# A change to a kernel

A Trainium2 kernel in raw Bass. Each change is traced through the code before it is run; then its result is given, and at the end why.

## The inputs

From the reference program:

~~~python
D_MODEL = 1024
BATCH = 1
SEQ = 512
DEPTH = 1
NSA_HEADS = 8
NSA_KV_GROUPS = 2
NSA_HEAD_DIM = 64
CMP_BLOCK = 32
CMP_STRIDE = 16
CMP_HIDDEN = 128
SEL_BLOCK = 64
SEL_TOPK = 8
WINDOW = 512
Q_BLOCK = 128
GLA_HEADS = 4
GLA_DK = 64
GLA_DV = 128
GLA_CHUNK = 64
GLA_LOWRANK = 16
GLA_TAU = 16.0
D_FF = 2816
EPS = 1e-6
NEG_INF = -1e30
FORCE = 1e9
NSA_Q_W = NSA_HEADS * NSA_HEAD_DIM
NSA_KV_W = NSA_KV_GROUPS * NSA_HEAD_DIM
GLA_K_W = GLA_HEADS * GLA_DK
GLA_V_W = GLA_HEADS * GLA_DV
D_MIX = NSA_Q_W + GLA_V_W
IN_SPLITS = (NSA_Q_W, NSA_KV_W, NSA_KV_W, NSA_KV_W, NSA_KV_W, NSA_KV_W, NSA_KV_W, NSA_HEADS * 3, GLA_K_W, GLA_K_W, GLA_V_W, GLA_V_W, GLA_LOWRANK)
D_IN_PROJ = sum(IN_SPLITS)
D_POOL = D_MODEL
POOL_GROUPS = 4
POOL_GROUP_DIM = D_POOL // POOL_GROUPS
POOL_WINDOWS = (2, 4, 8, 16)
D_MLSTM = D_MODEL
MLSTM_HEADS = 4
HEAD_DIM = D_MLSTM // MLSTM_HEADS
N_DIRS = 2
CONV_WIDTH = 5
CHUNK = 128
N_BRANCHES = 2
NEG_INIT = -1e30
_drawn_inputs = setup_inputs
def setup_inputs(seed=0):
    out = dict(first_inputs(seed))
    for name, value in second_inputs(seed + 1).items():
        if name != "x":
            out[name + "_2"] = value
    return out
def setup_inputs(seed=0):
    import zlib
    import numpy as np
    out = dict(_drawn_inputs(seed))
    spreads = {}
    factors = {'ffn1_norm': 3.915,
     'nsa_pe_k': 64.0,
     'nsa_pe_v': 32.961,
     'gla_norm': 21.793,
     'ffn2_norm': 5.996,
     'conv_qk_b_2': 8.0,
     'b_igate_2': 51.494,
     'nsa_w1_k': 5.354,
     'nsa_w2_k': 5.082}
    for name, (base, spread) in spreads.items():
        noise = np.random.default_rng([zlib.crc32(name.encode()), seed]).standard_normal(out[name].shape)
        drawn = base * np.exp(spread * noise) if base else spread * noise
        out[name] = __import__('jax').numpy.asarray(drawn.astype(out[name].dtype))
    for name, factor in factors.items():
        out[name] = (out[name] * factor).astype(out[name].dtype)
    return out
~~~

## The kernel

This version passes the check below. Parts that the changes do not touch are left out, as marked.

~~~python
from contextlib import ExitStack
import concourse.bass as bass
import numpy as np
from concourse import mybir
F32 = mybir.dt.float32
F32R = mybir.dt.float32r
I32 = mybir.dt.int32
ALU = mybir.AluOpType
ACT = mybir.ActivationFunctionType
AX = mybir.AxisListType
P = 128
T = 512
D = 1024
DC = D // P
TT = T // P
FF = 2816
FT = FF // P
EPS = 1e-6
NEG = -1e30
NH, NG, DH = 8, 2, 64
HPG = NH // NG
# ... lines 22 to 24 left out
GH, GDK, GDV, GC = 4, 64, 128, 64
LOWR = 16
MH, MD, MC = 4, 256, 128
NCH = T // MC
VW = MD + 1
# ... lines 30 to 32 left out
MT_KC, MT_VC, MT_GATE, MT_GK, MT_GQ, MT_Q, MT_VS, MT_VW, MT_KS, MT_KW, MT_GR, MT_GV = (
    0, 1, 2, 3, 5, 7, 11, 12, 13, 14, 15, 19)
MTILES = 23
def kept(t):
    return t if t < MT_Q else t - HPG
RING = 3
POOL_ADDS = 4
PV_BANK = 4
HALF_BANK, ADD_BANK = 5, 7
O_AT = 2 * P
GO_BANKS = (6, 7, 5, 6)
LIN_SLOTS = 3
# ... lines 45 to 65 left out
for _name, _width in (("ident", P), ("ones", P), ("eps", 1), ("one", 1), ("dist", T), ("keep", T),
                      ("gmask", P), ("cvalid", TT * NC32), ("slope", NH), ("upper", P), ("lower", P),
# ... lines 68 to 71 left out
FIRST_CONST = CONSTS["dist"][0]
PARAMS = {}
_at = 0
for _name, _width in (("g_ffn1", DC), ("g_mix", DC), ("g_ffn2", DC), ("g_final", DC), ("g_pre", DC),
                      ("g_post", DC), ("b_a", 2), ("g_gla", 1), ("pool_scale", DC), ("conv_w", 16 * CONV),
                      ("conv_b", 16), ("g_mlstm", DC), ("b_merge", 2 * DC), ("b_if", 1), ("pe", 32),
                      ("w2", 2 * DH), ("w_a2", GH * GDK)):
# ... lines 79 to 83 left out
        self.engine, self.sem, self.n, self.offset = engine, sem, 0, 0
# ... lines 85 to 93 left out
def build(nc, dram, out):
    with ExitStack() as ctx:
        def sb(name, shape, dt=F32, scope=ctx):
            return scope.enter_context(nc.sbuf_tensor(name, shape, dt))
        def sem(name):
            return ctx.enter_context(nc.semaphore(name))
        ps = ctx.enter_context(nc.psum_tensor("ps", [P, 8, T], F32))
# ... lines 101 to 112 left out
        g_col = sb("g_col", [P, GH * TT])
# ... lines 114 to 116 left out
        def c_(name):
            at, width = CONSTS[name]
            return const[:, at:at + width]
# ... lines 120 to 122 left out
        ident, ones = c_("ident"), c_("ones")
# ... lines 124 to 134 left out
        queries = sb("queries", [P, HPG, T], F32, own)
        own.close()
        o_hi = sb("o_hi", [P, HPG, T], F32R, mixer)
# ... lines 138 to 140 left out
        o_lo = sb("o_lo", [P, HPG, T], F32R, mixer)
# ... lines 142 to 144 left out
        pc_t = sb("pc_t", [P, NH, T], F32, mixer)
        third_t = pc_t[:, 4:4 + NG, :]
        gel_four, pc_t = pc_t[:, NG, 0:NG * HPG * NC32].rearrange("p (g n) -> p g n", g=NG), pc_t[:, 0:NG, :]
        own = ExitStack()
        gtmp = sb("gtmp", [P, 8, T], F32, own)
        own.close()
# ... lines 151 to 157 stand in the diff
        gel = sb("gel", [P, 2, NG * NC32], F32, mixer)
        kc_t = sb("kc_t", [P, NC32], F32, mixer)
# ... lines 160 to 165 stand in the diff
        state = sb("state", [P, 2, 2, GDV], F32, mixer)
        mixer.close()
        second = ExitStack()
        n_hi = sb("n_hi", [P, DC, T], F32R, second)
        n_lo = sb("n_lo", [P, DC, T], F32R, second)
# ... lines 171 to 206 left out
        prob = scr[:, 0:2 * RING, :]
# ... lines 208 to 213 left out
        o_tok = proj[:, kept(MT_GV):kept(MT_GV) + GH, :]
        square_junk = scr[:, 2 * RING, :]
        gated_v = proj[:, kept(MT_GR):kept(MT_GR) + GH, :]
# ... lines 217 to 235 left out
        bias_done = sem("bias_done")
        score_ready, neg_done, exp_done = sem("score_ready"), sem("neg_done"), sem("exp_done")
        prob_done, turn_ready, prob_t_done = sem("prob_done"), sem("turn_ready"), sem("prob_t_done")
        pv_done, oc_done = sem("pv_done"), sem("oc_done")
        o_hi_done, o_lo_done = sem("o_hi_done"), sem("o_lo_done")
        z_ready, gln_done, b_done, eb_done = sem("z_ready"), sem("gln_done"), sem("b_done"), sem("eb_done")
        kst_diff, kst_exp, kst_done = sem("kst_diff"), sem("kst_exp"), sem("kst_done")
        kst_turned, gv_turned = sem("kst_turned"), sem("gv_turned")
# ... lines 244 to 251 stand in the diff
        w_hi_done, w_lo_done = sem("w_hi_done"), sem("w_lo_done")
        unit_done = sem("unit_done")
        small_in = sem("small_in")
        x_in = [sem(f"x_in{c}") for c in range(DC // 2)]
        sq_done = sem("sq_done")
# ... lines 257 to 275 left out
        BATCH_PARTS = [((0, 3),), ((0, 0), (0, 2)), ((0, 1), (1, 1)), ((1, 0), (1, 2)), ((1, 3),)]
        PER_J = len(BATCH_PARTS)
        NBATCH = HPG * PER_J
        def parts_of(n):
            at, found = 0, []
            for i, (b, qt) in enumerate(BATCH_PARTS[n % PER_J]):
                w = (qt + 1) * P
                found.append((i, b, qt, at, w))
                at += w
            assert at == T
            return n // PER_J, found
        def parts_before(n):
            return sum(len(BATCH_PARTS[k % PER_J]) for k in range(n))
        def column(n, i, g):
            return 4 * (n % RING) + 2 * i + g
        HEADS_OF = [(h, h // 2, h % 2) for h in range(GH)]
# ... lines 292 to 337 left out
        NM_BANKS, IN_BANKS = (7, 3), (4, 5)
# ... lines 339 to 378 left out
        def _(pool):
# ... lines 380 to 383 left out
            def tails(first, end):
                if first % 2:
                    tail(first, 1)
                    first += 1
                with pool.Fori(first // 2, end // 2) as i:
                    for slot in range(2):
                        tail(2 * i + slot, slot)
# ... lines 391 to 397 stand in the diff
                nc.gpsimd.tensor_tensor(own, own, g_col[:, tt * GH:(tt + 1) * GH].unsqueeze(2).to_broadcast([P, GH, GDV]), ALU.mult
                                        ).then_inc(go_scaled, 1)
            for h in range(GH):
                pool.wait_ge(go_hi, h + 1)
                nc.gpsimd.tensor_tensor(h_lo[:, 4 + h, :], gated_v[:, h, :], h_hi[:, 4 + h, :].bitcast(F32), ALU.subtract
                                        ).then_inc(go_lo, 1)
            tails(U_MIXOUT + 2, NUNITS)
            for n in range(POOL_ADDS):
                pool.wait_ge(sum_done, n + 1)
                nc.gpsimd.tensor_tensor(sum_piece(n), sum_piece(n), x_piece(n), ALU.add).then_inc(x_out_pool, 1)
        @block.tensor
        def _(pe):
# ... lines 410 to 478 left out
            def ffn(u0, n, norm_of):
                def pair(i, first=False):
                    for f in range(2):
                        pe.wait_ge(hid_done, FT * n + 2 * i + f + 1)
                        for m in range(2):
# ... lines 484 to 492 left out
                            elif first and (f, m) == (1, 0):
# ... lines 494 to 532 left out
            def project():
                for u in range(MTILES):
# ... lines 535 to 539 left out
                    elif u == 2:
                        row_of_roots(1)
                    elif u == 3:
                        decay_arguments()
                    elif u == 4:
                        turn_gates()
                    elif u == 6:
                        compress(0)
                    elif u == 7:
                        compress(1)
                    elif u == 10:
                        compressed_heads()
                    elif u == 11:
                        turn_state_keys()
                    elif u == 12:
                        compressed_scores()
                    elif u == 13:
                        turn_values()
                    elif u == 17:
                        turn_compressed()
                    elif u == 20:
# ... lines 561 to 564 left out
                    elif u == 21:
                        scores(1)
                        turn_linear_values(1)
            def decay_arguments():
                pe.wait_ge(proj_done, 2 + MT_GATE + 1)
                r = slice(32, 32 + LOWR)
# ... lines 571 to 573 left out
            def turn_gates():
                for tt in range(TT):
                    at = slice(tt * P, (tt + 1) * P)
# ... lines 577 to 604 left out
            def compressed_scores():
                pe.wait_ge(proj_done, 2 + MT_Q + HPG)
# ... lines 607 to 637 left out
            def scores(n):
                j, parts = parts_of(n)
                for i, b, qt, at, w in parts:
                    for g in range(NG):
                        r = slice(g * DH, (g + 1) * DH)
                        if n >= 1 and i == 0:
                            pe.wait_ge(neg_done, 2 * parts_before(n) - 1 + g)
# ... lines 645 to 647 left out
            def attention():
                def turn(n):
                    for g in range(NG):
                        pe.wait_ge(prob_done, 2 * parts_before(n + 1) - 1 + g)
# ... lines 652 to 657 left out
                def values(n):
                    j, parts = parts_of(n)
# ... lines 660 to 677 left out
                def linear_scores(tt):
                    tok = slice(tt * P, (tt + 1) * P)
                    if tt == 0:
                        pe.wait_ge(gv_copied, GH)
                    else:
                        pe.wait_ge(o_copied, tt)
# ... lines 684 to 705 left out
                def linear_inter(n):
                    if n:
# ... lines 708 to 714 left out
                        mm.then_inc(a_used, 1)
                def linear_turn(tt):
                    pe.wait_ge(go_scaled, tt + 1)
# ... lines 718 to 964 left out
            to_stream(U_MIXOUT, 2, Joined(o_hi, h_hi), Joined(o_lo, h_lo),
                      lambda k: (o_lo_done, k + 2) if k < HPG else (go_lo, k - HPG + 1))
# ... lines 967 to 980 left out
        def _(act):
# ... lines 982 to 986 left out
            def load_root():
                nc.scalar.activation(spare[:, :], c_("one"), ACT.Sqrt)
            def load_exponential():
                nc.scalar.activation(spare[:, :], c_("one"), ACT.Exp)
            def squares(n, lo, hi):
                for c in range(lo, hi):
# ... lines 993 to 996 left out
                    nc.scalar.activation(scr[:, c, :], x[:, c, :], ACT.Square).then_inc(sq_done, 1)
            def raw_head(n, c, gain):
# ... lines 999 to 1002 left out
                nc.scalar.activation(h_hi[:, c, :], x[:, c, :], ACT.Copy, scale=weight(gain, c)).then_inc(raw_hi_done, 1)
            def root(n):
                act.wait_ge(ssq_done, n + 1)
                nc.scalar.activation(r_col[:, :], ps[:, 0, 0:TT], ACT.Sqrt, scale=1.0 / D, bias=c_("eps")).then_inc(rms_done, 1)
# ... lines 1007 to 1009 left out
            def root_of_both():
                act.wait_ge(ssq_done, 4)
                nc.scalar.activation(x_col[:, :], ps[:, 5, 0:TT], ACT.Sqrt, scale=1.0 / D, bias=c_("eps")).then_inc(rms_done, 1)
                act.wait_ge(mean_done, 1)
                nc.scalar.activation(r_col[:, :], g_col[:, 0:TT], ACT.Sqrt, scale=1.0 / D, bias=c_("eps")).then_inc(rms_done, 1)
# ... lines 1015 to 1057 left out
            def project():
# ... lines 1059 to 1061 left out
                def take(u):
# ... lines 1063 to 1065 left out
                    elif u == 2:
                        root_row(1)
                    elif MT_GR < u <= MT_GR + GH:
# ... lines 1069 to 1072 left out
                for u in range(MTILES):
# ... lines 1074 to 1076 left out
                    elif u == 4:
                        decay_arguments()
                    elif u == 5:
                        logarithms()
                    elif u in (6, 7):
                        decays(u - 6)
                    elif u == 8:
# ... lines 1084 to 1086 left out
                    elif u == 9:
# ... lines 1088 to 1092 left out
                        for g in range(NG):
                            own = gel[:, 1, g * NCMP:g * NCMP + NC32].unsqueeze(1).to_broadcast([P, HPG, NC32])
                            nc.scalar.activation(gel_four[:, g, :].rearrange("p (j n) -> p j n", j=HPG), own, ACT.Copy
                                                 ).then_inc(gel_done, 1)
                    elif u == 14:
# ... lines 1098 to 1100 left out
                    elif u == 18:
                        act.wait_ge(cmp_pe, 6)
                        nc.scalar.activation(pc_t[:, 1, :], ps[:, 5, :], ACT.Copy).then_inc(pct_done[1], 1)
                    elif u == 20:
                        load_exponential()
                        exponent(0)
                    elif u == 21:
# ... lines 1108 to 1110 left out
            def linear_values(h):
                act.wait_ge(gv_turned, h + 1)
                nc.scalar.activation(gv_tok[:, :, h * GDV:(h + 1) * GDV],
# ... lines 1114 to 1122 left out
            def decay_arguments():
                for m in range(2):
                    act.wait_ge(z_ready, m + 1)
                    nc.scalar.activation(gtmp[:, 4 * m, :], ps[:, 6 + m, :], ACT.Identity, bias=p_("b_a", m, m + 1))
                    link(nc.scalar.activation(gtmp[:, 4 * m + 1, :], ps[:, 6 + m, :], ACT.Abs, bias=p_("b_a", m, m + 1)))
            def logarithms():
                for m in range(2):
                    link(nc.scalar.activation(gtmp[:, 4 * m + 2, :], gtmp[:, 4 * m + 1, :], ACT.Exp, scale=-1.0))
                for m in range(2):
                    nc.scalar.activation(gtmp[:, 4 * m + 1, :], gtmp[:, 4 * m + 2, :], ACT.Ln, bias=c_("one")
                                         ).then_inc(gln_done, 1)
            def decays(m):
                b = gtmp[:, 4 * m + 3, :]
                act.wait_ge(b_done, m + 1)
                nc.scalar.activation(decay[:, m, :], b, ACT.Exp, scale=1.0 / 16).then_inc(eb_done, 1)
                nc.scalar.activation(gtmp[:, 4 * m + 1, :], b, ACT.Exp, scale=-1.0 / 16).then_inc(eb_done, 1)
                act.wait_ge(kst_diff, m + 1)
                nc.scalar.activation(gtmp[:, 4 * m + 2, :], gtmp[:, 4 * m + 2, :], ACT.Exp,
                                     scale=1.0 / 16).then_inc(kst_exp, 1)
            def exponent(n):
                for i, b, qt, at, w in parts_of(n)[1]:
                    for g in range(NG):
                        own, col = prob[:, 2 * (n % RING) + g, at:at + w], column(n, i, g)
                        act.wait_ge(neg_done, 2 * (parts_before(n) + i) + g + 1)
                        nc.scalar.activation(own, own, ACT.Exp, scale=-1.0, bias=nmax[:, col:col + 1],
                                             accum_out=psum_l[:, col:col + 1]).then_inc(exp_done, 1)
            def attention():
                def copy(n):
                    if n >= 3:
                        act.wait_ge(pv_done, n - 2)
                    for g in range(NG):
                        act.wait_ge(turn_ready, 2 * n + g + 1)
                        nc.scalar.activation(turned(n, g), ps[:, 2 + g, :], ACT.Copy).then_inc(prob_t_done, 1)
                def head_of(j):
# ... lines 1157 to 1171 stand in the diff
                for n in range(NBATCH):
                    if n == 0:
                        linear_values(2)
# ... lines 1175 to 1187 stand in the diff
                load_root()
                for h in range(2, GH):
                    linear_head(h)
                head_of(HPG - 1)
            def to_stream(u0, n, gain):
                for c in range(DC - 1):
                    head(unit(u0 + c + 2))
                    if c < HPG:
# ... lines 1196 to 1198 left out
                for c in range(HPG, DC):
# ... lines 1200 to 1202 left out
            def take_values(half):
                act.wait_ge(unit_done, U_VALUES[half] + V_UNITS)
                for tt in range(TT):
                    nc.scalar.activation(values_out_of(tt, half), ps[:, tt, :].rearrange("p (h d) -> p h d", h=2), ACT.Copy,
                                         scale=r_col[:, tt:tt + 1]).then_inc(values_out, 1)
# ... lines 1208 to 1230 left out
            def scale_x(c):
                nc.scalar.activation(x[:, c, :], x[:, c, :], ACT.Copy, scale=p_("g_final", c, c + 1)).then_inc(xg_done, 1)
            def gate_logarithms():
                act.wait_ge(gates_out, 1)
                z, bif = rows_of[3], p_("b_if")
                nc.scalar.activation(rows_of[0], z, ACT.Identity, bias=bif)
                link(nc.scalar.activation(rows_of[1], z, ACT.Abs, bias=bif))
                link(nc.scalar.activation(rows_of[2], rows_of[1], ACT.Exp, scale=-1.0))
                nc.scalar.activation(rows_of[1], rows_of[2], ACT.Ln, bias=c_("one")).then_inc(row_l, 1)
# ... lines 1240 to 1248 left out
            def mlstm(h, units=True, core=True):
# ... lines 1250 to 1255 left out
                def activate(j):
# ... lines 1257 to 1261 left out
                    nc.scalar.activation(qk[:, j, :], scr[:, 2 + j % 2, :], ACT.Silu, bias=p_("conv_b")[:, src]
                                         ).then_inc(qk_done, 1)
                def centre(j):
# ... lines 1265 to 1268 left out
                    nc.scalar.activation(scr[:, 2 + j % 2, :], ps[:, head_bank(j, core), :], ACT.Copy,
                                         scale=p_("conv_w")[:, bass.ds(at, 1)])
                def project(j):
# ... lines 1272 to 1277 left out
                    elif j < 6:
# ... lines 1279 to 1286 left out
                def squared():
                    act.wait_ge(num_done, 8 * p + 8)
                    act.wait_ge(num_ready, 8 * p + 8)
                    for c in range(NCH):
                        nc.scalar.activation(sq_junk[:, c, :], h_tok[:, c, :], ACT.Square, accum_out=ssq[:, c:c + 1]
                                             ).then_inc(hsq_done, 1)
                def root():
                    act.wait_ge(hsq_done, NCH * p + NCH)
                    nc.scalar.activation(r_col[:, :], ssq[:, :], ACT.Sqrt, scale=1.0 / MD, bias=c_("eps")
# ... lines 1296 to 1302 left out
                for j in range(HEAD_UNITS + 1):
# ... lines 1304 to 1312 left out
                    for i in () if units else GATE_B_AT_ACT[j]:
# ... lines 1314 to 1317 left out
                        nc.scalar.activation(merged[:, i, :], ps[:, i % 2, :], ACT.Sigmoid,
                                             bias=p_("b_merge", DC + i, DC + i + 1)).then_inc(ev_done, 1)
# ... lines 1320 to 1323 left out
            def merge_a():
                with act.Fori(0, DC // 2) as i:
                    for j in range(2):
# ... lines 1327 to 1329 left out
                        nc.scalar.activation(gate[:, j, :], ps[:, 4 + 2 * j, :], ACT.Sigmoid,
                                             bias=p_("b_merge")[:, bass.ds(2 * i + j, 1)]).then_inc(mg_sig, 1)
# ... lines 1332 to 1335 left out
            def pooled():
# ... lines 1337 to 1341 left out
                for j in range(DC):
# ... lines 1343 to 1352 left out
                    for tt in range(TT):
                        at = slice(tt * P, (tt + 1) * P)
                        ins = nc.scalar.activation(x[:, j, at], ps[:, 4 + j % 4, at], ACT.Copy, scale=x_col[:, tt:tt + 1])
                    ins.then_inc(xt_done, 1)
# ... lines 1357 to 1368 left out
            def output():
# ... lines 1370 to 1372 left out
                for tt in range(TT - 1):
                    act.wait_ge(out_done, tt + 1)
                    nc.scalar.activation(merged[:, 2 * (tt % 2):2 * (tt % 2) + 2, :], ps[:, 2 * tt:2 * tt + 2, :], ACT.Square,
                                         accum_out=g_col[:, tt:tt + 1]).then_inc(osq_done, 1)
# ... lines 1377 to 1379 left out
                for half in range(2):
                    act.wait_ge(out_done, TT + half)
                    nc.scalar.activation(merged[:, 2 + half, :], ps[:, 2 * TT - 2 + half, :], ACT.Square,
                                         accum_out=g_col[:, TT - 1 + half:TT + half]).then_inc(osq_done, 1)
                    act.wait_ge(osq_done, TT + half)
                    if half == 0:
                        nc.scalar.activation(g_col[:, TT - 1:TT], g_col[:, TT - 1:TT], ACT.Identity, scale=1.0 / D,
                                             bias=c_("eps")).then_inc(half_done, 1)
# ... lines 1388 to 1398 left out
            for c in range(DC):
# ... lines 1400 to 1403 left out
                elif c == 6:
# ... lines 1405 to 1425 left out
        def _(dve):
# ... lines 1427 to 1431 left out
            def add_square(n, c):
                dve.wait_ge(sq_done, DC * n + c + 1)
                if n == 3:
                    if c == 1:
                        chain.link(nc.vector.tensor_scalar(r_row[:, :], scr[:, 0, :], g_square[:, 0:1], None, ALU.mult))
                    chain.link(nc.vector.scalar_tensor_tensor(r_row[:, :], scr[:, c, :], g_square[:, c:c + 1], r_row[:, :],
                                                              ALU.mult, ALU.add))
                ins = nc.vector.tensor_tensor(scr[:, 0, :], scr[:, 0, :], scr[:, c, :], ALU.add)
                if c < DC - 1:
                    chain.link(ins)
                else:
                    ins.then_inc(sqsum_done, 1)
            def inverse(n):
                dve.wait_ge(rms_done, n + 1)
                nc.vector.reciprocal(r_col[:, :], r_col[:, :]).then_inc(rstd_done, 1)
            def inverse_of_both():
                dve.wait_ge(rms_done, 4)
                mean = g_col[:, 0:TT]
                chain.link(nc.vector.reciprocal(x_col[:, :], x_col[:, :]))
# ... lines 1451 to 1453 left out
                chain.link(nc.vector.reciprocal(r_col[:, :], r_col[:, :]))
                nc.vector.tensor_tensor(r_col[:, :], r_col[:, :], x_col[:, :], ALU.mult).then_inc(rstd_done, 1)
            def ffn(u0, n, norm_of, gain):
# ... lines 1457 to 1476 left out
                for half in range(2):
                    for d in range(4 * half, 4 * half + 4):
# ... lines 1479 to 1482 left out
                        nc.vector.scalar_tensor_tensor(x[:, d, :], ps[:, d, :], 0.5, x[:, d, :],
                                                       ALU.mult, ALU.add).then_inc(x_done, 1)
# ... lines 1485 to 1490 left out
            def take(first, end):
                for u in range(first, end):
                    dve.wait_ge(unit_done, U_PROJ + u + 1)
                    if MT_GQ <= u < MT_Q + HPG:
                        dst = queries[:, u - MT_Q, :] if u >= MT_Q else tile_(u)
                        ins = nc.vector.scalar_tensor_tensor(dst, ps[:, project_bank(u), :], DH ** -0.5, r_row[:, :],
                                                             ALU.mult, ALU.mult)
                    else:
                        ins = nc.vector.tensor_tensor(tile_(u), ps[:, project_bank(u), :], r_row[:, :], ALU.mult)
                    ins.then_inc(proj_done, 1)
            def beside_projections():
# ... lines 1502 to 1509 left out
                for s in range(2):
                    for half in range(2):
                        r = slice(half * DH, (half + 1) * DH)
                        for part in range(2):
# ... lines 1514 to 1516 left out
                            ins = nc.vector.tensor_tensor(rows[r, s, part * 8:part * 8 + 8, :, :], src,
                                                          pos.to_broadcast([DH, 8, NG, NCMP]), ALU.add)
                    ins.then_inc(rows_done, 1)
                take(5, 7)
                for m in range(2):
# ... lines 1522 to 1524 left out
                    nc.vector.tensor_tensor_scan(s[3], c_("keep"), s[2], 0.0, ALU.mult, ALU.add).then_inc(b_done, 1)
# ... lines 1526 to 1556 left out
                for g in range(NG):
                    hs = slice(g * HPG, (g + 1) * HPG)
                    psc = ps[:, 6 + g, :].rearrange("p (q h n) -> p q h n", q=TT, h=HPG)
                    ins = nc.vector.tensor_tensor(c_score[:, :, hs, :], psc, cb[:, :, hs, :], ALU.add)
                chain.link(ins)
# ... lines 1562 to 1564 left out
                chain.link(nc.vector.tensor_reduce(c_max[:, :], sc3, AX.X, ALU.max))
                nc.vector.tensor_tensor(sc3, sc3, rep_(c_max[:, :]), ALU.subtract).then_inc(cexp_ready, 1)
# ... lines 1567 to 1574 left out
                chain.link(nc.vector.tensor_reduce(c_sum[:, :], sc3, AX.X, ALU.add))
                chain.link(nc.vector.reciprocal(c_max[:, :], c_sum[:, :]))
                g0 = gate_tok[:, :, :].rearrange("p q (h b) -> p (q h) b", b=3)[:, :, 0]
                chain.link(nc.vector.tensor_tensor(c_sum[:, :], c_max[:, :], g0, ALU.mult))
                valid = c_("cvalid").rearrange("p (q n) -> p q n", q=TT).unsqueeze(2).to_broadcast([P, TT, NH, NC32])
                chain.link(nc.vector.tensor_tensor(c_score, c_score, valid, ALU.mult))
                nc.vector.tensor_tensor(sc3, sc3, rep_(c_sum[:, :]), ALU.mult).then_inc(cprob_done, 1)
                take(15, 19)
                dve.wait_ge(cmp_pe, 5)
                nc.vector.tensor_copy(pc_t[:, 0, :], ps[:, 4, :]).then_inc(pct_done[0], 1)
                take(19, 21)
                biases(0)
# ... lines 1587 to 1601 stand in the diff
                            dve.wait_ge(score_ready, 2 * parts_before(n + 1) - 1 + g)
# ... lines 1603 to 1609 stand in the diff
                    j, parts = parts_of(n)
                    sums = psum_l[:, column(n, 0, 0):column(n, 0, 0) + 2 * len(parts)]
                    dve.wait_ge(exp_done, 2 * parts_before(n + 1))
                    nc.vector.reciprocal(sums, sums).then_inc(rl_done, 1)
                    dve.wait_ge(rl_done, n + 1)
                    for i, b, qt, at, w in parts:
                        for g in range(NG):
                            h, col = j + HPG * g, column(n, i, g)
                            own = prob[:, 2 * (n % RING) + g, at:at + w]
                            nc.vector.tensor_scalar(own, own, psum_l[:, col:col + 1],
                                                    gate_tok[:, qt, 3 * h + b + 1:3 * h + b + 2], ALU.mult, ALU.mult
# ... lines 1621 to 1625 left out
                def linear_mask(tt):
# ... lines 1627 to 1629 left out
                    nc.vector.copy_predicated(intra[:, :, :, :],
                                              c_("gmask").bitcast(I32).unsqueeze(1).unsqueeze(1).to_broadcast([P, 2, 2, P]),
                                              ps[:, HALF_BANK:HALF_BANK + 2, 0:O_AT].rearrange("p e (m t) -> p e m t", m=2)).then_inc(a_done, 1)
                def linear_state(n):
# ... lines 1634 to 1636 left out
                    if n >= 2:
                        dve.wait_ge(a_used, n - 1)
                    for m in range(2):
                        at = n % 2 * 2 * GDV + m * GDV
                        new, add = state[:, m, (n + 1) % 2, :], ps[:, ADD_BANK, at:at + GDV]
                        if n == 0:
                            ins = nc.vector.tensor_copy(new, add)
                        else:
                            end = n * GC + GC - 1
                            ins = nc.vector.scalar_tensor_tensor(new, state[:, m, n % 2, :], decay[:, m, end:end + 1], add,
# ... lines 1647 to 1653 stand in the diff
                    dve.wait_ge(go_turned, tt + 1)
                    dve.wait_ge(gr_done, GH)
                    own = gated_v[:, :, tt * P:(tt + 1) * P]
                    nc.vector.scalar_tensor_tensor(own, ps[:, GO_BANKS[tt], :].rearrange("p (h t) -> p h t", h=GH), p_("g_gla"), own,
                                                   ALU.mult, ALU.mult).then_inc(go_done, 1)
                def linear(n):
                    tt, step = (n - 1) // LIN_SLOTS, (n - 1) % LIN_SLOTS
                    if 1 <= n <= TT * LIN_SLOTS:
                        if step == 0:
                            linear_mask(tt)
                        elif step == 1:
                            if tt:
                                linear_state(2 * tt - 1)
# ... lines 1667 to 1675 stand in the diff
                for n in range(NBATCH):
                    finish(n)
                    if n == 0:
                        take(22, 23)
# ... lines 1680 to 1688 stand in the diff
                for c in range(DC):
                    dve.wait_ge(unit_done, u0 + c + 1)
                    nc.vector.tensor_tensor(x[:, c, :], ps[:, 2 + c % 2, :], x[:, c, :], ALU.add).then_inc(x_done, 1)
                    if c < HPG:
                        raw_tail(n, c, gain)
                    if 1 <= c < DC - 1:
                        add_square(n, c)
                for c in range(HPG, DC):
# ... lines 1697 to 1722 left out
            def gates():
                fwd, bwd = slice(0, 32), slice(32, 64)
# ... lines 1725 to 1730 left out
                nc.vector.tensor_tensor_scan(b[fwd], keep[fwd], lf[fwd], 0.0, ALU.mult, ALU.add)
                chain.link(nc.vector.tensor_tensor_scan(b[bwd, ::-1], keep[bwd, ::-1], lf[bwd, ::-1], 0.0,
                                                        ALU.mult, ALU.add))
                chain.link(nc.vector.tensor_tensor(a[0:64], z[0:64], b[0:64], ALU.subtract))
                nc.vector.tensor_tensor_scan(cm[fwd], reset[fwd], a[fwd], NEG, ALU.add, ALU.max)
                chain.link(nc.vector.tensor_tensor_scan(cm[bwd, ::-1], reset[bwd, ::-1], a[bwd, ::-1], NEG,
                                                        ALU.add, ALU.max))
            def row_ends():
                fwd, bwd = slice(0, 32), slice(32, 64)
# ... lines 1740 to 1745 left out
                for s in range(NCH):
                    one = slice(s, s + 1)
                    chain.link(nc.vector.tensor_tensor(ma[:, one], cl[:, one], mb[:, one], ALU.max))
                    if s + 1 < NCH:
                        chain.link(nc.vector.tensor_tensor(mb[:, s + 1:s + 2], bl[:, one], ma[:, one], ALU.add))
# ... lines 1751 to 1755 left out
                for r in (fwd, bwd):
                    ins = nc.vector.tensor_tensor(chunks(raw_m, r), chunks(cm, r), spread(mb, r), ALU.max)
                chain.link(ins)
# ... lines 1759 to 1761 left out
                chain.link(nc.vector.tensor_tensor(raw_f, b[0:64], raw_m, ALU.add))
# ... lines 1763 to 1774 left out
            def mlstm(h, units=True, core=True):
                p = h - 1
                def convolve(j):
# ... lines 1778 to 1780 left out
                    for k in (0, 1, 3, 4):
                        tap, w = qk_pad[:, j % 2, k:k + T], p_("conv_w")[:, bass.ds(at + k, 1)]
                        ins = nc.vector.scalar_tensor_tensor(acc, tap, w, acc, ALU.mult, ALU.add)
                        if k < CONV - 1:
                            chain.link(ins)
                    ins.then_inc(conv_done, 1)
# ... lines 1787 to 1797 left out
                def keys():
                    for d in range(2):
                        ins = nc.vector.tensor_tensor(sel[:, d, :], ident[:, bass.ds(p + 32 * d, 1)].to_broadcast([P, P]),
                                                      ident[:, bass.ds(p + 32 * d + 64, 1)].to_broadcast([P, P]), ALU.add)
                    ins.then_inc(sel_done, 1)
# ... lines 1803 to 1809 left out
                def decays(d):
                    dve.wait_ge(nm_ready, 2 * p + d + 1)
                    for c in range(NCH):
                        at = slice(c * MC, (c + 1) * MC)
                        ins = nc.vector.scalar_tensor_tensor(d_mat[:, d, at], ps[:, NM_BANKS[d], at], a_tok[:, c, bass.ds(p + 32 * d, 1)],
                                                             c_(("upper", "lower")[d]), ALU.add, ALU.add)
                    ins.then_inc(dlog_done, 1)
                    dve.wait_ge(in_ready, 2 * p + d + 1)
                    for e in range(2):
                        ins = nc.vector.scalar_tensor_tensor(q_sc[:, d, e, :], qk[:, e, :], MD ** -0.5, ps[:, IN_BANKS[d], :],
                                                             ALU.mult, ALU.mult)
                    ins.then_inc(qs_done, 1)
# ... lines 1822 to 1827 left out
                def step(n):
                    s, d = STEPS[n]
                    c = chunk_of(s, d)
                    if s < NCH - 1:
# ... lines 1832 to 1835 left out
                        for e in range(2):
                            new, add = c_state[:, d, e, :], ps[:, add_bank(n) + e, 0:VW]
                            if s == 0:
                                ins = nc.vector.tensor_copy(new, add)
                            else:
                                at = bass.ds(p * NCH + d * MH * NCH + s, 1)
                                ins = nc.vector.scalar_tensor_tensor(new, new, keep_bc[:, at], add, ALU.mult, ALU.add)
                        ins.then_inc(c_done, 1)
# ... lines 1844 to 1847 left out
                    chain.link(nc.vector.reciprocal(den[:, d:d + 1], den[:, d:d + 1]))
# ... lines 1849 to 1851 left out
                    else:
                        nc.vector.scalar_tensor_tensor(h_tok[:, c, :], num, rden, h_tok[:, c, :], ALU.mult, ALU.add
                                                       ).then_inc(num_done, 1)
                def roots():
                    dve.wait_ge(hrms_done, p + 1)
                    nc.vector.reciprocal(r_col[:, :], r_col[:, :]).then_inc(hrstd_done, 1)
# ... lines 1858 to 1875 left out
                def run(needed, *parts):
                    for part, *arg in parts if needed else ():
# ... lines 1878 to 1905 left out
            def merge_a():
                with dve.Fori(0, DC // 2) as i:
                    chain.enter(i, 2)
                    for j in range(2):
# ... lines 1910 to 1914 left out
                        nc.vector.tensor_tensor(m, m, gate[:, j, :], ALU.add).then_inc(mg_done, 1)
# ... lines 1916 to 2000 left out
def constants():
    c = np.zeros((P, CONST_COLS), np.float32)
    def put(name, value):
        at, width = CONSTS[name]
# ... lines 2005 to 2010 left out
    dist = p[:, None] - (np.arange(T)[None, :] - (T - P))
# ... lines 2012 to 2078 left out
        at, width = PARAMS[name]
# ... lines 2080 to 2117 left out
~~~

## The check

Each version is built for the chip and then run in the instruction-level simulator with its race detector on. The run must end, and the outputs must be finite and agree with the reference within bounds. A version can fail by a data race, a semaphore race, a deadlock, NaN or inf, wrong values, a read of memory that it has not written, or a refusal by the build. The simulator fills memory that was never written with NaN and refuses most reads of bytes that still belong to an earlier tile.

## Change 1, to the kernel above

~~~diff
--- before.py
+++ after.py
@@ -151,7 +151,7 @@
         prob_t = sb("prob_t", [P, 4, T], F32, mixer)
         bias = sb("bias", [P, NG, T], F32, mixer)
         beyond = sb("beyond", [P, 2, T], F32, mixer)
-        nmax, psum_l = beyond[:, 0, 0:4 * RING], beyond[:, 1, 0:4 * RING]
+        biases_of = [bias, beyond]
         proj = sb("proj", [P, MTILES - HPG, T], F32, mixer)
         v_tok = sb("v_tok", [P, TT, 2, NG * DH], F32, mixer)
         gate_tok = sb("gate_tok", [P, TT, 3 * NH], F32, mixer)
@@ -160,6 +160,7 @@
         vc_tok = sb("vc_tok", [P, NG, DH], F32, mixer)
         c_max = sb("c_max", [P, TT * NH], F32, mixer)
         c_sum = sb("c_sum", [P, TT * NH], F32, mixer)
+        nmax, psum_l = c_max[:, 0:4 * RING], c_sum[:, 0:4 * RING]
         decay = sb("decay", [P, 2, T], F32, mixer)
         gv_tok = sb("gv_tok", [P, TT, GH * GDV], F32, mixer)
         intra = sb("intra", [P, 2, 2, P], F32, mixer)
@@ -244,8 +245,9 @@
         kst_copied, gv_copied = sem("kst_copied"), sem("gv_copied")
         a_ready, a_done, a_used, i_used = sem("a_ready"), sem("a_done"), sem("a_used"), sem("i_used")
         add_ready, state_done = sem("add_ready"), sem("state_done")
-        gsq_done, grms_done = sem("gsq_done"), sem("grms_done")
-        grstd_done, o_copied, go_scaled = sem("grstd_done"), sem("o_copied"), sem("go_scaled")
+        gsq_done, mean_sq = sem("gsq_done"), sem("mean_sq")
+        root_bits, root_step = sem("root_bits"), sem("root_step")
+        o_copied, go_scaled = sem("o_copied"), sem("go_scaled")
         rl_done = sem("rl_done")
         go_turned, go_done, go_hi, go_lo = sem("go_turned"), sem("go_done"), sem("go_hi"), sem("go_lo")
         raw_full = [sem("raw_full0"), sem("raw_full1")]
@@ -391,7 +393,21 @@
                 if end % 2:
                     tail(end - 1, 0)
             tails(U_FFN1, U_MIXOUT + 2)
-            pool.wait_ge(grstd_done, 1)
+            v, t, y = c_sum[:, 16:32], c_max[:, 16:32], g_col[:, :]
+            pool.wait_ge(gsq_done, GH * TT)
+            nc.gpsimd.tensor_scalar(v, y, 1.0 / GDV, EPS, ALU.mult, ALU.add).then_inc(mean_sq, 1)
+            pool.wait_ge(root_bits, 1)
+            nc.gpsimd.tensor_scalar(y, y, 2.0 ** -65 / 1.48, None, ALU.mult).then_inc(root_step, 1)
+            for n in range(3):
+                pool.wait_ge(root_step, 4 * n + 1)
+                nc.gpsimd.tensor_tensor(t, y, y, ALU.mult).then_inc(root_step, 1)
+                pool.wait_ge(root_step, 4 * n + 2)
+                nc.gpsimd.tensor_tensor(t, t, v, ALU.mult).then_inc(root_step, 1)
+                pool.wait_ge(root_step, 4 * n + 3)
+                nc.gpsimd.tensor_scalar(t, t, -0.5, 1.5, ALU.mult, ALU.add).then_inc(root_step, 1)
+                pool.wait_ge(root_step, 4 * n + 4)
+                nc.gpsimd.tensor_tensor(y, y, t, ALU.mult).then_inc(root_step, 1)
+            pool.wait_ge(root_step, 13)
             for tt in range(TT):
                 own = o_tok[:, tt, :].rearrange("p (h d) -> p h d", h=GH)
                 pool.wait_ge(o_copied, tt + 1)
@@ -1157,15 +1173,11 @@
                     act.wait_ge(oc_done, j + 1)
                     nc.scalar.activation(o_hi[:, j, :], ps[:, PV_BANK, :], ACT.Copy).then_inc(o_hi_done, 1)
                 def linear_squares(tt):
-                    act.wait_ge(a_used, 2 * tt + 1)
-                    for h, m, half in HEADS_OF:
-                        k, at = 2 * half + m, O_AT + m * P
-                        nc.scalar.activation(square_junk[:, k * P:(k + 1) * P], ps[:, HALF_BANK + half, at:at + P], ACT.Square,
+                    act.wait_ge(o_copied, tt + 1)
+                    for k in range(GH):
+                        at = slice(k * P, (k + 1) * P)
+                        nc.scalar.activation(square_junk[:, at], o_tok[:, tt, at], ACT.Square,
                                              accum_out=g_col[:, tt * GH + k:tt * GH + k + 1]).then_inc(gsq_done, 1)
-                def linear_root():
-                    act.wait_ge(gsq_done, GH * TT)
-                    nc.scalar.activation(g_col[:, :], g_col[:, :], ACT.Sqrt, scale=1.0 / GDV, bias=c_("eps")
-                                         ).then_inc(grms_done, 1)
                 def linear_head(h):
                     act.wait_ge(go_done, TT)
                     nc.scalar.activation(h_hi[:, 4 + h, :], gated_v[:, h, :], ACT.Copy).then_inc(go_hi, 1)
@@ -1175,13 +1187,11 @@
                         linear_values(3)
                     if n + 2 < NBATCH:
                         exponent(n + 2)
-                    if n and n % LIN_SLOTS == 0 and n <= TT * LIN_SLOTS:
-                        linear_squares(n // LIN_SLOTS - 1)
                     copy(n)
                     if n % PER_J == 1 and n > 1:
                         head_of(n // PER_J - 1)
-                    if n == TT * LIN_SLOTS + 1:
-                        linear_root()
+                    if n and n % LIN_SLOTS == 0 and n <= TT * LIN_SLOTS:
+                        linear_squares(n // LIN_SLOTS - 1)
                     if n == NBATCH - 1:
                         linear_head(0)
                         linear_head(1)
@@ -1587,15 +1597,18 @@
                 negative(0)
                 take(21, 22)
             def biases(j):
-                if j:
-                    dve.wait_ge(neg_done, 2 * parts_before(PER_J * j))
+                if j >= 2:
+                    dve.wait_ge(neg_done, 2 * parts_before(PER_J * (j - 1)))
                 for g in range(NG):
                     h = j + HPG * g
-                    ins = nc.vector.tensor_scalar(bias[:, g, :], c_("dist"), c_("slope")[:, h:h + 1], None, ALU.mult)
+                    ins = nc.vector.tensor_scalar(biases_of[j % 2][:, g, :], c_("dist"), c_("slope")[:, h:h + 1], None,
+                                                  ALU.mult)
                 ins.then_inc(bias_done, 1)
-                dve.wait_ge(bias_done, j + 1)
             def negative(n):
-                for i, b, qt, at, w in parts_of(n)[1]:
+                j, parts = parts_of(n)
+                if n % PER_J == 0:
+                    dve.wait_ge(bias_done, j + 1)
+                for i, b, qt, at, w in parts:
                     for g in range(NG):
                         col = column(n, i, g)
                         if i == 0:
@@ -1603,7 +1616,7 @@
                         if n >= RING and i == 0:
                             dve.wait_ge(turn_ready, 2 * (n - RING) + g + 1)
                         nc.vector.tensor_tensor_reduce(prob[:, 2 * (n % RING) + g, at:at + w], ps[:, g, at:at + w],
-                                                       bias[:, g, T - w:T], -1.0, 3.0e38, ALU.add, ALU.min,
+                                                       biases_of[j % 2][:, g, T - w:T], -1.0, 3.0e38, ALU.add, ALU.min,
                                                        nmax[:, col:col + 1]).then_inc(neg_done, 1)
             def attention():
                 def finish(n):
@@ -1647,7 +1660,7 @@
                                                                  ALU.mult, ALU.add)
                     ins.then_inc(state_done, 1)
                 def linear_copy(tt):
-                    dve.wait_ge(gsq_done, GH * (tt + 1))
+                    dve.wait_ge(a_used, 2 * tt + 1)
                     nc.vector.tensor_copy(o_tok[:, tt, :].rearrange("p (e d) -> p e d", e=2),
                                           ps[:, HALF_BANK:HALF_BANK + 2, O_AT:T]).then_inc(o_copied, 1)
                 def linear_out(tt):
@@ -1667,9 +1680,6 @@
                             linear_state(2 * tt)
                         else:
                             linear_copy(tt)
-                    elif n == TT * LIN_SLOTS + 2:
-                        dve.wait_ge(grms_done, 1)
-                        nc.vector.reciprocal(g_col[:, :], g_col[:, :]).then_inc(grstd_done, 1)
                     elif GO_SLOT <= n < GO_SLOT + TT:
                         linear_out(n - GO_SLOT)
                 negative(1)
@@ -1680,9 +1690,9 @@
                     if n % PER_J == 2 and n > 2:
                         tail_of(n // PER_J - 1)
                     if n + 2 < NBATCH:
-                        if (n + 2) % PER_J == 0:
-                            biases((n + 2) // PER_J)
                         negative(n + 2)
+                    if n % PER_J == 1 and n // PER_J < HPG - 1:
+                        biases(n // PER_J + 1)
                     linear(n)
                 tail_of(HPG - 1)
             def to_stream(u0, n, gain):
~~~

### Trace

1. The diff, hunk by hunk.
- 151: `biases_of = [bias, beyond]`; `nmax`, `psum_l` leave `beyond`.
- 160: `nmax`, `psum_l` become columns 0..11 of `c_max` and `c_sum` (4 * RING = 12; the buffers have TT * NH = 32 columns).
- 244: drops `grms_done`, `grstd_done`; declares `mean_sq`, `root_bits`, `root_step`.
- 391, pool: `wait_ge(grstd_done, 1)` gives way to a mean, a scaling of `g_col` and three rounds on `c_sum[:, 16:32]` and `c_max[:, 16:32]`.
- 1157, ACT: squares read `o_tok` behind `o_copied`, not PSUM; `linear_root` goes.
- 1175, ACT: squares move behind `copy(n)`; the root call goes.
- 1587 and 1603, DVE: two bias buffers, wait moved into `negative`.
- 1647, DVE: `linear_copy` waits on `a_used`.
- 1667, DVE: the reciprocal branch goes.
- 1680, DVE: `biases` is issued after `negative(n + 2)`.

2. Columns. The compressed softmax uses all 32 columns of `c_max` and `c_sum`. Does `nmax` land on live data? The last printed reader of `c_max` is the multiply `c_sum = c_max * g0`, which is linked. `negative(0)` is traced later on the same engine, after `take(15, 19)` and `take(19, 21)`. The last printed reader of `c_sum` is the multiply that increments `cprob_done`. ACT's first write of `psum_l` is in `exponent(0)` at u == 20, after its wait `cmp_pe` 6 at u == 18. DVE itself waits `cmp_pe` 5 before `biases(0)`. The lines by which PE gets from `cprob_done` to `cmp_pe` are left out, so that edge is not fully printed; nothing printed contradicts it. Columns 16..31 are disjoint from 0..11.

3. Bias buffers. `BATCH_PARTS` holds 1, 2, 2, 2, 1 parts, so `parts_before(5)` = 8 and PER_J = 5.
- `biases(0)` fills `bias`; `negative(0)` waits `bias_done` 1.
- At n = 1, after `negative(3)`, `biases(1)` fills `beyond`. `negative(5)`, issued at n = 3, waits `bias_done` 2.
- At n = 6, `biases(2)` refills `bias` behind `neg_done` 16, which covers batches 0..4; `negative(8)` was already issued, so the count is reachable. `negative(10)` comes at n = 8.
- At n = 11, `biases(3)` refills `beyond` behind `neg_done` 32, batches 0..9; `negative(13)` has been issued. `negative(15)` comes at n = 13.
`n // PER_J < HPG - 1` stops at n = 11. Both buffers are [P, 2, T]. Batches 1..4 carry no `bias_done` wait, but batch 0 of the same j did, on the same engine. This part closes.

4. Copy and squares. `linear_copy(tt)` waits `a_used` 2 * tt + 1, the very value under which the removed ACT squares read the same `HALF_BANK` columns. The old `gsq_done` wait kept ACT's read and DVE's read of those banks apart; now ACT reads `o_tok` in SBUF, so that pair no longer exists. For tt = 0 DVE copies at n = 3 (step 2) and raises `o_copied` to 1; ACT's squares at n = 3 wait for 1. For tt = 3, both fall at n = 12 and `o_copied` is 4. Does the column order survive? The copy writes `e` major from `HALF_BANK + e`, so block k = 2 * half + m, matching the old k. GH * TT = 16 increments arrive on `gsq_done`, one per ACTIVATE.

5. The pool chain's head. `pool.wait_ge(gsq_done, GH * TT)` is met at 16. `nc.gpsimd.tensor_scalar(v, y, 1.0 / GDV, EPS, ALU.mult, ALU.add).then_inc(mean_sq, 1)` then raises `mean_sq` to 1. All operands are SBUF, as GpSimd needs. Next comes `pool.wait_ge(root_bits, 1)`. Who increments `root_bits`?
The name is created in hunk 244 by `root_bits, root_step = sem("root_bits"), sem("root_step")`. The added lines name `root_bits` only there and in the pool's wait. It did not exist before the diff, so unchanged left-out lines cannot increment it under that name. Likewise nothing waits on `mean_sq`.

6. Could an increment sit in a hunk that was not shown? The line offsets run +1, +2, +16, +12, +10, +13, +13, +13, +10, and each header starts where the previous hunk's growth puts it: 1157 to 1173 is +16, 1175 to 1187 is +12, 1680 to 1690 is +10. No hidden hunk changes the length. The removed DVE branch `elif n == TT * LIN_SLOTS + 2` is where a step from `mean_sq` to `root_bits` would naturally sit, and hunk 1667 leaves nothing in its place: its context goes from `linear_copy(tt)` straight to `elif GO_SLOT <= n`. So `root_bits` stays 0.

7. Consequences. The pool stops before its first write of `y`. `root_step` stays 0 and `go_scaled` is never raised. PE's `pe.wait_ge(go_scaled, tt + 1)` in `linear_turn(0)` holds, `go_turned` does not rise, and DVE's `linear_out(0)` holds at `dve.wait_ge(go_turned, tt + 1)`. ACT's `linear_head(0)` waits `go_done` TT for ever. The pool's later `tails(U_MIXOUT + 2, NUNITS)` is never reached either. The Trainium skill's page "Debugging Trainium Hangs" lists an unsatisfiable semaphore wait among the causes of kernel hangs; this is that case.

8. The rest of the pool chain, briefly. Each of the 13 `root_step` increments comes from the pool and each wait precedes the next: n = 2 waits 9, 10, 11, 12, then 13. The counts fit. Even were the wait absent, `y` would still be a sum of squares rather than a seed built from exponent bits, since the scaling by 2 ** -65 / 1.48 expects another value in `g_col`. That lies behind the stall and is not met.

9. Weighing. The column aliases, bias buffers and the new copy order show no printed fault ahead of the stall; the one edge not fully printed is from `cprob_done` to `cmp_pe`. The wait on `root_bits` has no producer on any schedule, so it is certain, whereas nothing else found ranks as more than possible. The forecast is that the run stops with the pool at that wait and the other engines behind it. The rest of the change is complete working code, not a stub.

Verdict before the run: it deadlocks (chance of passing: 2 in 100).

### Result

The version deadlocked.

~~~text
DeadlockException: Deadlock detected!
simulate(): machine quiescent with 35 timeline(s) still parked — deadlock:
  core 0 I-125: parked on SemWait { wait: SyncWait { sync_type: semaphore, id: 145, ant_name: Some("root_bits"), wait_mode: sem_ge_imm, wait_value: Some(1), wait_reg: None }, receive_overhead_ns: 35 }
  core 0 I-2075: parked on SemWait { wait: SyncWait { sync_type: semaphore, id: 148, ant_name: Some("go_scaled"), wait_mode: sem_ge_imm, wait_value: Some(1), wait_reg: None }, receive_overhead_ns: 29 }
[cut]
~~~

## Trying a fix

Step 5 of the trace found it. The message's first line is the pool's `wait_ge(root_bits, 1)`, a count that nothing raises. Its second, `go_scaled` for 1, agrees with PE's `linear_turn(0)` in step 7.

~~~diff
--- before.py
+++ after.py
@@ -1681,4 +1681,8 @@
                         else:
                             linear_copy(tt)
+                    elif n == TT * LIN_SLOTS + 2:
+                        dve.wait_ge(mean_sq, 1)
+                        nc.vector.tensor_scalar(g_col[:, :].bitcast(I32), c_sum[:, 16:32].bitcast(I32), -0.5, 2.0 ** 31,
+                                                ALU.mult, ALU.add).then_inc(root_bits, 1)
                     elif GO_SLOT <= n < GO_SLOT + TT:
                         linear_out(n - GO_SLOT)
~~~

At n = 14 DVE waits `mean_sq` and supplies `root_bits`; the squares end at n = 12, so no printed cycle appears. The word 2 ** 31 - i / 2 read as fp32, scaled by 2 ** -65 / 1.48, lies within about 5 percent of the inverse root, and three rounds remove that. The fp32 rounding of the integer is harmless to a seed. Risks are int32 operands with float immediates, the left-out tails, and a fault hidden until now; they weigh little. Chance of passing: 83 in 100.

The patched version passed the check.

The pass confirms that the missing count was the fault and that, in the simulator, the conversion of int32 operands with float immediates gives a usable seed; the patched version was not run on a chip. It cures the fault: DVE writes the seed and the pool's handshake closes. Nothing of the change is given up. The same arithmetic issued by the pool itself would likely do as well, untested. The margin of the three rounds was not measured.

## Why change 1 failed

The deciding rule is that a wait needs an increment that some engine can reach; it comes from the code and the message. Before the change, the DVE's reciprocal raised `grstd_done`, on which the pool waited. The Trainium skill's page "Debugging Trainium Hangs" names unsatisfiable semaphore waits as a cause, so a chip would hang too (not run).

The trace in hindsight. Steps 5 and 6 decided it, and they hold. One sentence of step 7 is false: ACT does not get as far as `linear_head(0)`, which it would issue at n = 19. `linear(n)` runs only for n below NBATCH = 20 and must fit TT calls of `linear_out`, so `GO_SLOT` is at most 16. The DVE, held in `linear_out(0)`, never issues `negative(19)`, and ACT parks at n = 17 at the latest, where `exponent(19)` waits on `neg_done`. The verdict does not rest on it. Step 8's remark on the seed is borne out by the patched version, which writes `g_col` before the scaling. Step 2 left the edge from `cprob_done` to `cmp_pe` to left-out lines; the patched version keeps those aliases and the race detector raised nothing, which settles it for the simulator only.

To carry over. When a change adds handshake semaphores, find for each new wait the increments that reach its count. An increment that nothing waits on is no deadlock in itself, but it can point to a step that is missing; here `root_bits` had no increment and `mean_sq` no waiter.
